# A change to a kernel

A Trainium2 kernel in raw Bass. Each change is traced through the code before it is run; then its result is given, and at the end why.

## The inputs

From the reference program:

~~~python
D_MODEL = 1024
BATCH = 1
SEQ = 1024
DEPTH = 2
DEC_BATCH = 8
DEC_SEQ = 4
PAST_LEN = 2048
PAGE_SIZE = 128
HEAD_DIM = 128
SB_HEADS = 12
BRANCH_WIDTH = 1536
MEM_HEADS = 4
MEM_WIDTH = 512
MIX_WIDTH = 2048
MEM_LEN = 256
POOL_WINDOWS = (2, 4, 8, 16)
POOL_GROUPS = 4
POOL_GROUP_WIDTH = 384
POOL_STATE_LEN = 15
POOL_IN_WIDTH = 4096
SB_IN_WIDTH = 7168
SB_BIAS_INIT = -7.0
Q_BLOCK = 128
RMS_EPS = 1e-6
N_POOL_LAYERS = (DEPTH + 1) // 2
N_SB_LAYERS = DEPTH // 2
kernel_name = "hybrid_pool_stickbreak_memory_decode_step"
_drawn_inputs = setup_inputs
def setup_inputs(seed: int = 0) -> dict:
    key = jax.random.key(seed)
    ks = jax.random.split(key, 21)
    f32 = jnp.float32
    n_pages = PAST_LEN // PAGE_SIZE
    n_used = DEC_BATCH * n_pages
    n_phys = n_used + n_used // 4
    def nrm(k, shape, scale=1.0):
        return jax.random.normal(k, shape, f32) * scale
    page_table = jax.random.permutation(ks[7], n_phys)[:n_used].reshape(DEC_BATCH, n_pages).astype(jnp.int32)
    return {
        "x_prompt": nrm(ks[0], (BATCH, SEQ, D_MODEL)),
        "x_sample": nrm(ks[1], (DEC_BATCH, DEC_SEQ, D_MODEL)),
        "cache_mem_k": nrm(ks[2], (DEPTH, DEC_BATCH, MEM_LEN, MEM_HEADS, HEAD_DIM)),
        "cache_mem_v": nrm(ks[3], (DEPTH, DEC_BATCH, MEM_LEN, MEM_HEADS, HEAD_DIM)),
        "state_pool": nrm(ks[4], (N_POOL_LAYERS, DEC_BATCH, POOL_STATE_LEN, BRANCH_WIDTH)),
        "cache_sb_k": nrm(ks[5], (N_SB_LAYERS, n_phys, PAGE_SIZE, SB_HEADS, HEAD_DIM)),
        "cache_sb_v": nrm(ks[6], (N_SB_LAYERS, n_phys, PAGE_SIZE, SB_HEADS, HEAD_DIM)),
        "page_table": page_table,
        "mem_prompt": nrm(ks[8], (BATCH, MEM_LEN, D_MODEL)),
        "norm_g": 1.0 + nrm(ks[9], (DEPTH, D_MODEL), 0.05),
        "w_in_pool": nrm(ks[10], (N_POOL_LAYERS, D_MODEL, POOL_IN_WIDTH), D_MODEL ** -0.5),
        "w_pool_grp": nrm(ks[11], (N_POOL_LAYERS, POOL_GROUPS, POOL_GROUP_WIDTH, POOL_GROUP_WIDTH), POOL_GROUP_WIDTH ** -0.5),
        "pool_scale": 1.0 + nrm(ks[12], (N_POOL_LAYERS, BRANCH_WIDTH), 0.05),
        "w_in_sb": nrm(ks[13], (N_SB_LAYERS, D_MODEL, SB_IN_WIDTH), D_MODEL ** -0.5),
        "sb_bias": SB_BIAS_INIT + nrm(ks[19], (N_SB_LAYERS, SB_HEADS), 0.3),
        "mem_norm_g": 1.0 + nrm(ks[14], (DEPTH, D_MODEL), 0.05),
        "w_mem_kv": nrm(ks[15], (DEPTH, D_MODEL, 2 * MEM_WIDTH), D_MODEL ** -0.5),
        "mem_q_g": 1.0 + nrm(ks[16], (DEPTH, HEAD_DIM), 0.05),
        "mem_k_g": 1.0 + nrm(ks[17], (DEPTH, HEAD_DIM), 0.05),
        "w_out": nrm(ks[18], (DEPTH, MIX_WIDTH, D_MODEL), MIX_WIDTH ** -0.5),
    }
def setup_inputs(seed=0):
    import zlib
    import numpy as np
    out = dict(_drawn_inputs(seed))
    spreads = {}
    factors = {'cache_sb_k': 3.065, 'pool_scale': 2.769, 'sb_bias': 8.0, 'mem_q_g': 8.0}
    for name, (base, spread) in spreads.items():
        noise = np.random.default_rng([zlib.crc32(name.encode()), seed]).standard_normal(out[name].shape)
        drawn = base * np.exp(spread * noise) if base else spread * noise
        out[name] = __import__('jax').numpy.asarray(drawn.astype(out[name].dtype))
    for name, factor in factors.items():
        out[name] = (out[name] * factor).astype(out[name].dtype)
    return out
~~~

## The kernel

This version passes the check below. Parts that the changes do not touch are left out, as marked.

~~~python
from contextlib import ExitStack
import concourse.bass as bass
from concourse import mybir
F32 = mybir.dt.float32
F32R = mybir.dt.float32r
I32 = mybir.dt.int32
ALU = mybir.AluOpType
ACT = mybir.ActivationFunctionType
AX_X = mybir.AxisListType.X
P = 128
D = 1024
KD = D // P
SEQ = 1024
NB_S, T_S = 8, 4
SAMPLES = NB_S * T_S
T = SEQ + SAMPLES
NT = 3
TT = T // NT
TILES = SEQ // P
LAST = T - P
HEADS, HD = 12, 128
BW = HEADS * HD
MH = 4
MW = MH * HD
MEM = 256
MJ = MEM // P
GROUPS, GB = 4, 3
# ... lines 28 to 36 left out
class Kit:
# ... lines 38 to 40 left out
    def sb(self, name, shape, dt=F32):
        return self.ctx.enter_context(self.nc.sbuf_tensor(self.tag + name, shape, dt))
# ... lines 43 to 45 left out
    def sem(self, name):
        handle = self.nc.alloc_semaphore(name=self.tag + name)
        self.sems.append(handle)
        return handle
# ... lines 50 to 57 left out
def setup_phase(nc, c, A):
    with ExitStack() as ctx:
# ... lines 60 to 63 left out
        rec = k.sb("rec", [P, 16])
        posf = k.sb("posf", [P, 16])
        bank = k.ps("bank", 2)
        loaded, made, turned, kept, steps = (k.sem(n) for n in ("loaded", "made", "turned", "kept", "steps"))
        NV = 46
        with nc.Block() as block:
            @block.sync
            def _(sp):
                sp.dma_start(rows[0:16, :], A["norm_g"].rearrange("l (k p) -> (l k) p", p=P)).then_inc(loaded, 16)
                sp.dma_start(rows[16:32, :], A["mem_norm_g"].rearrange("l (k p) -> (l k) p", p=P)).then_inc(loaded, 16)
                sp.dma_start(rows[32:44, :], A["pool_scale"].rearrange("l (k p) -> (l k) p", p=P)).then_inc(loaded, 16)
                sp.dma_start(rows[44:46, :], A["mem_q_g"]).then_inc(loaded, 16)
                sp.dma_start(row0[:, 0:2 * HD], A["mem_k_g"].rearrange("(o l) d -> o (l d)", o=1)).then_inc(loaded, 16)
                sp.dma_start(row0[:, 2 * HD:], A["sb_bias"]).then_inc(loaded, 16)
# ... lines 78 to 100 left out
            def _(pe):
                pe.wait_ge(made, 5)
                pe.wait_ge(loaded, 96)
                pe.transpose(bank[0][:, 0:NV], rows[0:NV, :], c["ident"][0:NV, 0:NV])
                pe.matmul(bank[1][:, 0:2 * HD + HEADS], c["ones"][0:1, :], row0[:, :], start=True,
                          stop=True).then_inc(turned, 1)
            @block.vector
            def _(dve):
                dve.wait_ge(steps, 3)
                dve.tensor_copy(posf[:, :], pos[:, :]).then_inc(kept, 1)
                dve.wait_ge(kept, 1)
                dve.reciprocal(rec[:, :], posf[:, :]).then_inc(kept, 1)
                dve.wait_ge(kept, 2)
                for g, w in enumerate(WINDOWS):
                    dve.tensor_scalar(c["short"][:, g, :], rec[:, :], float(w), 1.0, ALU.mult, ALU.max).then_inc(kept, 1)
                dve.wait_ge(turned, 1)
                dve.tensor_copy(c["vec"][:, :], bank[0][:, 0:NV]).then_inc(kept, 1)
                dve.tensor_copy(c["rowb"][:, :], bank[1][:, 0:2 * HD + HEADS]).then_inc(kept, 1)
                dve.wait_ge(made, 5)
                dve.tensor_scalar(c["neg_new"][:, :], c["keep_new"][:, :], 1.0, -NEG, ALU.subtract,
                                  ALU.mult).then_inc(kept, 1)
                dve.wait_ge(made, 4)
                dve.tensor_scalar(c["keep"][:, :], c["neg"][:, :], 1.0 / -NEG, 1.0, ALU.mult, ALU.add).then_inc(kept, 1)
def norm_phase(nc, c, A, hT_hi, hT_lo, source, i):
    with ExitStack() as ctx:
# ... lines 126 to 131 left out
        bank = k.ps("bank", 4)
        loaded = [k.sem(f"loaded{i}") for i in range(2)]
        squared, mean, root, inv, normed, turned, hi, lo = (
# ... lines 135 to 142 left out
            def _(sp):
                for t in range(N):
                    if t == 1:
                        sp.dma_start(grow[:, :], A["norm_g"][i].partition_broadcast(P)).then_inc(gained, 16)
                    if t >= 2:
                        sp.wait_ge(normed, t - 1)
                    pieces = source(t)
                    for r0, r1, src in pieces:
                        sp.dma_start(x[r0:r1, t % 2, :], src).then_inc(loaded[t % 2], 32 // len(pieces))
# ... lines 152 to 194 left out
            def _(pe):
                for t in range(N):
                    pe.wait_ge(normed, t + 1)
                    if t >= 2:
                        pe.wait_ge(lo, 2 * (t - 1))
                    for kk in range(KD):
                        ins = pe.transpose(bank[2 * (t % 2) + kk // 4][:, (kk % 4) * P:(kk % 4 + 1) * P],
                                           xn[:, t % 2, kk * P:(kk + 1) * P], c["ident"][:, :])
                        if kk % 4 == 3:
                            ins.then_inc(turned, 1)
def front_phase(nc, c, A, O, S, hT_hi, hT_lo, source):
    with ExitStack() as ctx:
# ... lines 207 to 222 left out
        mkT = k.sb("mkT", [P, MH, MEM])
        mv = k.sb("mv", [P, MJ, MW])
        ks = k.sb("ks", [P, 2, 4, 2 * MH])
        bank = k.ps("bank", 4)
# ... lines 227 to 237 left out
        after = {1: [("A", 0)], 2: [("W", 0)], 3: [("W", 1), ("T", 0)], 4: [("P", 0), ("W", 2), ("P", 1)],
                 5: [("K", 0), ("P", 2), ("W", 3)], 6: [("P", 3), ("W", 4), ("V", 0)],
                 7: [("W", 5), ("T", 1), ("P", 4), ("P", 5), ("W", 6)],
                 8: [("K", 1), ("P", 6), ("W", 7), ("P", 7), ("V", 1)]}
# ... lines 242 to 383 left out
                        dve.scalar_tensor_tensor(out=mT_lo[:, kk, :], in0=xT[:, kk, :], scalar=c["vec"][:, g:g + 1],
                                                 in1=mT_hi[:, kk, :].bitcast(F32), op0=ALU.mult,
                                                 op1=ALU.subtract).then_inc(s["tlo"], 1)
# ... lines 387 to 408 left out
                    dve.tensor_scalar(col(1, t), col(0, t), 1.0 / D, EPS, ALU.mult, ALU.add).then_inc(s["mean"], 1)
# ... lines 410 to 478 left out
def pool_phase(nc, c, A, O, S, hT_hi, hT_lo):
    with ExitStack() as ctx:
# ... lines 481 to 492 left out
        gate = k.sb("gate", [P, GB, T])
        state = k.sb("state", [NB_S * HIST, BW])
        tail = k.sb("tail", [SAMPLES, 2, GW])
        bank = k.ps("bank", 6)
        aux = k.ps("aux", 2)
        wl = [k.sem(f"wl{i}") for i in range(2)]
        names = ("whi wlo wgl uready uevac stl zeroed sturned pooled mixed mready sums tailt tailc stored "
                 "ystored carried").split()
        s = {n: k.sem(n) for n in names}
# ... lines 502 to 505 left out
        def finish_group(sp, g):
            sp.wait_ge(s["tailc"], 2 * g + 2)
            sp.dma_start(O["pool_p"][0, 0, :, g * GW:(g + 1) * GW], tail[0:HIST, 0, :]).then_inc(s["stored"], 16)
            sp.dma_start(O["pool_s"][0, :, HIST - T_S:HIST, g * GW:(g + 1) * GW], tail[:, 1, :]).then_inc(s["stored"], 16)
            for m in range(GB):
                sp.wait_ge(s["mixed"], 9 + 9 * g + 3 * m + 3)
                sp.dma_start(S["yT"][g * GB + m], gate[:, m, :]).then_inc(s["ystored"], 16)
        with nc.Block() as block:
            @block.sync
            def _(sp):
                sp.dma_start(state[:, :], A["state_pool"][0].rearrange("b s n -> (b s) n")).then_inc(s["stl"], 16)
                sp.dma_start(O["pool_s"][0, :, 0:HIST - T_S, :], A["state_pool"][0, :, T_S:HIST, :]).then_inc(s["carried"], 16)
# ... lines 518 to 534 left out
                sp.wait_ge(s["stored"], 32 * GROUPS)
                sp.wait_ge(s["carried"], 16)
            @block.scalar
            def _(act):
                def part(j):
# ... lines 540 to 542 left out
                    act.activation(w_hi[j % 2][:, :, :], w[j % 2][:, :, :], ACT.Copy).then_inc(s["whi"], 1)
# ... lines 544 to 573 left out
            def _(dve):
# ... lines 575 to 586 left out
                for g, window in enumerate(WINDOWS):
# ... lines 588 to 590 left out
                    dve.tensor_copy(us[:, :, :, 0:HIST], aux[1][:, 0:GB * NB_S * HIST].rearrange(
                        "p (m b s) -> p m b s", m=GB, b=NB_S)).then_inc(s["zeroed"], 1)
# ... lines 593 to 596 left out
                    for m in range(GB):
# ... lines 598 to 605 left out
                        step(dve.tensor_tensor(a[:, HIST:HIST + 16], a[:, HIST:HIST + 16], c["short"][:, g, :], ALU.mult))
                        dve.wait_ge(s["sums"], done[0])
                        dve.scalar_tensor_tensor(out=pooledT[:, m, 0:SEQ], in0=a[:, HIST:EXT], scalar=1.0 / window,
                                                 in1=up[:, m, HIST:EXT], op0=ALU.mult, op1=ALU.subtract)
                        ins = dve.scalar_tensor_tensor(
                            out=pooledT[:, m, SEQ:T].rearrange("p (b t) -> p b t", t=T_S), in0=sa[:, :, HIST:SX],
                            scalar=1.0 / window, in1=us[:, m, :, HIST:SX], op0=ALU.mult, op1=ALU.subtract)
# ... lines 613 to 618 left out
                    for e in range(2):
                        dve.wait_ge(s["tailt"], 2 * g + e + 1)
                        if g:
                            dve.wait_ge(s["stored"], 32 * g)
                        rows = HIST if e == 0 else SAMPLES
                        dve.tensor_copy(tail[0:rows, e, :], aux[e][0:rows, 0:GW]).then_inc(s["tailc"], 1)
                    for m in range(GB):
                        for n in range(NT):
                            dve.wait_ge(s["mready"], 9 * g + 3 * m + n + 1)
                            dve.wait_ge(s["uevac"], 18 * g + 9 + 3 * m + n + 1)
                            dve.scalar_tensor_tensor(out=gate[:, m, unit(n)], in0=bank[(m % 2) * 3 + n][:, 0:TT],
                                                     scalar=c["vec"][:, 32 + GB * g + m:33 + GB * g + m],
                                                     in1=gate[:, m, unit(n)], op0=ALU.mult, op1=ALU.mult).then_inc(s["mixed"], 1)
# ... lines 632 to 634 left out
            def _(pe):
                pe.wait_ge(s["stl"], 16)
                for g in range(GROUPS):
                    if g:
                        pe.wait_ge(s["tailc"], 2 * g)
                    for m in range(GB):
                        ins = pe.transpose(aux[1][:, m * NB_S * HIST:(m + 1) * NB_S * HIST],
                                           state[:, (g * GB + m) * P:(g * GB + m + 1) * P],
                                           c["ident"][0:NB_S * HIST, 0:NB_S * HIST])
# ... lines 644 to 659 left out
                    for m in range(GB):
                        ins = pe.transpose(aux[0][0:HIST, m * P:(m + 1) * P], up[:, m, SEQ:SEQ + HIST], c["ident"][:, :])
                    ins.then_inc(s["tailt"], 1)
                    for m in range(GB):
                        ins = pe.transpose(aux[1][0:SAMPLES, m * P:(m + 1) * P], un[:, m, :], c["ident"][:, :])
# ... lines 665 to 676 left out
                            ins.then_inc(s["mready"], 1)
def memory_attention_phase(nc, c, A, O, S, yT, i, w_src, q0, g0, hT_hi, hT_lo):
    with ExitStack() as ctx:
        k = Kit(nc, ctx, f"a{i}_")
        WC = 2 * P
        qT = k.sb("qT", [P, MH, T])
# ... lines 683 to 689 stand in the diff
        names = "wl whi wlo ready evac squares padded sqready".split()
        s = {n: k.sem(n) for n in names}
        unit = lambda n: slice(n * TT, (n + 1) * TT)
        with ExitStack() as wctx:
            kw = Kit(nc, wctx, f"aw{i}_")
            w = kw.sb("w", [P, KD, WC])
# ... lines 696 to 699 left out
            def _(sp):
                for j in range(4):
                    if j:
                        sp.wait_ge(s["wlo"], j)
                    off = (q0 if j < 2 else g0) + (j % 2) * WC
                    sp.dma_start(w[:, :, :], w_src[:, off:off + WC].rearrange("(k p) n -> p k n", p=P)
# ... lines 706 to 723 stand in the diff
                    act.wait_ge(s["wl"], 16 * (j + 1))
                    if j >= 2:
                        act.wait_ge(s["ready"], 6 * (j - 1))
                    act.activation(w_hi[j % 2][:, :, :], w[:, :, :], ACT.Copy).then_inc(s["whi"], 1)
                part(0)
                part(1)
                for blk in range(2 * MH):
                    for n in range(NT):
                        act.wait_ge(s["ready"], 3 * blk + n + 1)
                        src = bank[(blk % 2) * 3 + n][:, 0:TT]
                        if blk < MH:
                            ins = act.activation(qT[:, blk, unit(n)], src, ACT.Copy)
                        else:
                            ins = act.activation(gate[:, blk - MH, unit(n)], src, ACT.Silu)
# ... lines 738 to 741 left out
            def _(dve):
                def rest(j):
                    dve.wait_ge(s["whi"], j + 1)
                    dve.tensor_tensor(w_lo[j % 2][:, :, :], w[:, :, :], w_hi[j % 2][:, :, :].bitcast(F32),
                                      ALU.subtract).then_inc(s["wlo"], 1)
                for j in range(4):
                    rest(j)
            @block.tensor
            def _(pe):
                for blk in range(2 * MH):
                    j = blk // 2
                    pe.wait_ge(s["wlo"], j + 1)
                    for n in range(NT):
                        if blk >= 2:
                            pe.wait_ge(s["evac"], 3 * (blk - 2) + n + 1)
                        for kk in range(KD):
                            m = blk % 2
                            ins = product3(pe, bank[(blk % 2) * 3 + n][:, 0:TT], w_hi[j % 2][:, kk, m * P:(m + 1) * P],
                                           w_lo[j % 2][:, kk, m * P:(m + 1) * P], hT_hi[:, kk, unit(n)],
                                           hT_lo[:, kk, unit(n)], kk == 0, kk == KD - 1)
# ... lines 762 to 769 stand in the diff
        rsum = k.sb("rsum", [P, 2, MH])
        e = k.sb("e", [P, 2, MH, MEM])
        pT = k.sb("pT", [P, MH, MJ, P])
        sx = k.sb("sx", [P, 4])
# ... lines 774 to 782 stand in the diff
            if t >= 1:
                act.wait_ge(s["pv"], t)
            act.activation(pT[:, 0:2, :, :], bank[4][:, :].rearrange("p (h j q) -> p h j q", h=2, j=MJ),
                           ACT.Copy).then_inc(s["ptA"], 1)
        with nc.Block() as block:
            @block.sync
            def _(sp):
                for b in range(NB_S):
                    if b == 2:
                        sp.dma_start(c["mkT"][:, :, :].rearrange("p h m -> p (h m)"), S["mkT"][i]).then_inc(s["own"], 16)
                        sp.dma_start(c["mv"][:, :, :], O["mem_v"][i, 0].rearrange("(j p) h d -> p j (h d)", p=P)
                                     ).then_inc(s["own"], 16)
                    if b >= 2:
                        sp.wait_ge(s["ktr"], 2 * (b - 1))
# ... lines 797 to 806 stand in the diff
                    sp.dma_start(yT[HEADS + h], gate[:, h, :]).then_inc(s["stored"], 16)
                sp.wait_ge(s["stored"], 16 * MH)
            @block.scalar
            def _(act):
                act.wait_ge(s["mean"], 1)
# ... lines 812 to 820 stand in the diff
                               accum_out=sx[:, 2:3]).then_inc(s["sex"], 1)
                for t in range(TILES):
                    act.wait_ge(s["nbs"], t + 1)
                    if t >= 2:
                        act.wait_ge(s["tr"], 2 * (t - 1))
                    for h in range(MH):
                        act.activation(e[:, t % 2, h, :], bank[2 * (t % 2) + h // 2][:, (h % 2) * MEM:(h % 2 + 1) * MEM],
                                       ACT.Exp, bias=nb[:, t % 2, h:h + 1], scale=st[:, 3, t * MH + h:t * MH + h + 1],
# ... lines 829 to 838 stand in the diff
                dve.tensor_scalar(st[:, 0, :], bank[7][:, 0:NC], 1.0 / HD, EPS, ALU.mult, ALU.add).then_inc(s["mean"], 1)
                dve.wait_ge(s["root"], 1)
                dve.reciprocal(st[:, 2, :], st[:, 1, :]).then_inc(s["inv"], 1)
                dve.wait_ge(s["inv"], 1)
# ... lines 843 to 853 stand in the diff
                dve.scalar_tensor_tensor(out=sx[:, 1:2], in0=sx[:, 0:1], scalar=-1.0, in1=st[:, 3, NC - 1:NC],
                                         op0=ALU.mult, op1=ALU.mult).then_inc(s["snb"], 1)
                def maxima(t):
                    for half in range(2):
                        dve.wait_ge(s["score"], 2 * t + half + 1)
                        ins = dve.reduce_max(mx[:, t % 2, 2 * half:2 * half + 2],
                                             bank[2 * (t % 2) + half][:, :].rearrange("p (h m) -> p h m", h=2), AX_X)
                    ins.then_inc(s["mxs"], 1)
                    dve.wait_ge(s["mxs"], t + 1)
                    if t >= 2:
                        dve.wait_ge(s["ex"], MH * (t - 1))
                    dve.scalar_tensor_tensor(out=nb[:, t % 2, :], in0=mx[:, t % 2, :], scalar=-1.0,
                                             in1=st[:, 3, t * MH:(t + 1) * MH], op0=ALU.mult, op1=ALU.mult
                                             ).then_inc(s["nbs"], 1)
                def weights(t):
# ... lines 869 to 875 stand in the diff
                    dve.wait_ge(s["pv"], t + 1)
                    tile = slice(t * P, (t + 1) * P)
                    dve.tensor_tensor(gate[:, :, tile], bank[6][:, :].rearrange("p (h q) -> p h q", h=MH),
                                      gate[:, :, tile], ALU.mult).then_inc(s["ym"], 1)
                maxima(0)
                dve.wait_ge(s["sex"], 1)
                dve.reciprocal(sx[:, 3:4], sx[:, 2:3]).then_inc(s["srec"], 1)
                dve.wait_ge(s["srec"], 1)
                dve.tensor_scalar(es[:, :], es[:, :], sx[:, 3:4], None, ALU.mult).then_inc(s["snrm"], 1)
                for t in range(TILES):
                    if t + 1 < TILES:
                        maxima(t + 1)
                    weights(t)
                    dve.wait_ge(s["tr"], 2 * t + 2)
                    if t >= 1:
                        dve.wait_ge(s["pv"], t)
# ... lines 892 to 937 stand in the diff
                    for h in range(MH):
                        ins = pe.matmul(bank[2 * (t % 2) + h // 2][:, (h % 2) * MEM:(h % 2 + 1) * MEM],
# ... lines 940 to 956 stand in the diff
                                ins = pe.transpose(bank[4 + q][:, (hh * MJ + j) * P:(hh * MJ + j + 1) * P],
                                                   e[:, t % 2, 2 * q + hh, j * P:(j + 1) * P], c["ident"][:, :])
                        ins.then_inc(s["tr"], 1)
                    pe.wait_ge(s["ptA"], t + 1)
                    pe.wait_ge(s["ptD"], t + 1)
                    if t >= 1:
                        pe.wait_ge(s["ym"], t)
                    for h in range(MH):
                        for j in range(MJ):
# ... lines 966 to 984 stand in the diff
        KM = 2 * D // P
        CH = 2
        w = [k.sb(f"w{n}", [P, CH, D]) for n in range(2)]
        w_hi = k.sb("w_hi", [P, KM, D], F32R)
        w_lo = k.sb("w_lo", [P, KM, D], F32R)
# ... lines 990 to 993 left out
        bank = k.ps("bank", 4)
        wl = [k.sem(f"wl{n}") for n in range(2)]
        xl = [k.sem(f"xl{n}") for n in range(2)]
        ol = [k.sem(f"ol{n}") for n in range(2)]
        s = {n: k.sem(n) for n in "yl whi wlo yhi ylo ready added".split()}
        N = TILES + 1
        NW = KM // CH
        tok = lambda t: t * P if t < TILES else LAST
        with nc.Block() as block:
# ... lines 1003 to 1029 left out
            def _(act):
                def part(t):
                    act.wait_ge(s["yl"], 16 * (t + 1))
                    if t >= 2:
                        act.wait_ge(s["ready"], 2 * (t - 1))
                    act.activation(y_hi[t % 2][:, :, :], y[:, :, :], ACT.Copy).then_inc(s["yhi"], 1)
                part(0)
                for j in range(NW):
                    act.wait_ge(wl[j % 2], 16 * (j // 2 + 1))
                    act.activation(w_hi[:, j * CH:(j + 1) * CH, :], w[j % 2][:, :, :], ACT.Copy).then_inc(s["whi"], 1)
                for t in range(1, N):
                    part(t)
# ... lines 1042 to 1061 left out
            def _(pe):
                for t in range(N):
                    pe.wait_ge(s["ylo"], t + 1)
                    if t >= 2:
                        pe.wait_ge(s["added"], 2 * (t - 1))
                    for kk in range(KM):
                        if t == 0 and kk % CH == 0:
                            pe.wait_ge(s["wlo"], kk // CH + 1)
                        for half in range(2):
                            n = slice(half * 512, (half + 1) * 512)
                            ins = product3(pe, bank[2 * (t % 2) + half][:, :], y_hi[t % 2][:, kk, :], y_lo[t % 2][:, kk, :],
                                           w_hi[:, kk, n], w_lo[:, kk, n], kk == 0, kk == KM - 1)
                            if kk == KM - 1:
                                ins.then_inc(s["ready"], 1)
def in_phase(nc, c, A, O, S, hT_hi, hT_lo):
    with ExitStack() as ctx:
# ... lines 1078 to 1081 left out
        stage = k.sb("stage", [P, 2, T])
        krows = k.sb("krows", [P, 2, TILES, P])
        knew = k.sb("knew", [SAMPLES, 2, P])
        VR = 4
        vrows = k.sb("vrows", [P, VR, KU])
        bank = k.ps("bank", 6)
        aux = k.ps("aux", 2)
        wl = [k.sem(f"wl{n}") for n in range(2)]
        sl = [k.sem(f"sl{n}") for n in range(2)]
        kl = [k.sem(f"kl{n}") for n in range(2)]
        vl = [k.sem(f"vl{n}") for n in range(VR)]
        s = {n: k.sem(n) for n in "whi wlo ready evac turned rowed vready vevac".split()}
        w_src = A["w_in_sb"][0]
        kinds = ["q"] * 4 + ["k"] * 4 + ["gate"] * 4 + ["v"] * 4
# ... lines 1096 to 1112 left out
        with nc.Block() as block:
            @block.sync
            def _(sp):
                def load(j):
                    if j >= 2:
                        sp.wait_ge(s["wlo"], j - 1)
                    sp.dma_start(w[j % 2][:, :, :], w_src[:, chunks[j][1]:chunks[j][1] + KU].rearrange(
                        "(k p) n -> p k n", p=P)).then_inc(wl[j % 2], 16)
                load(0)
                load(1)
                for b, (kind, h) in enumerate(blocks):
                    if b % GB == 1 and b // GB + 2 < 16:
                        load(b // GB + 2)
                    sp.wait_ge(s["evac"], 3 * b + 3)
                    sp.dma_start(target[kind][h], stage[:, b % 2, :]).then_inc(sl[b % 2], 16)
                    if b - 1 in kblocks:
                        store_krows(sp, b - 1)
                load(14)
                load(15)
            @block.gpsimd
            def _(gp):
                for u in range(VU):
                    j, t = u // N, u % N
                    gp.wait_ge(s["vevac"], u + 1)
                    cols = slice(j * KU, (j + 1) * KU)
                    if t < TILES:
                        dst = O["sbv_p"][0, 0, t * P:(t + 1) * P].rearrange("s h d -> s (h d)")[:, cols]
                        gp.dma_start(dst, vrows[:, u % VR, :]).then_inc(vl[u % VR], 16)
                    else:
                        dst = O["sbv_s"][0].rearrange("b t h d -> (b t) (h d)")[:, cols]
                        gp.dma_start(dst, vrows[P - SAMPLES:P, u % VR, :]).then_inc(vl[u % VR], 16)
                for n in range(VR):
                    gp.wait_ge(vl[n], 16 * (VU // VR))
                for n in range(2):
                    gp.wait_ge(sl[n], 16 * len(blocks) // 2)
                    gp.wait_ge(kl[n], 32 * len(kblocks) // 2)
            @block.scalar
            def _(act):
                def part(j):
# ... lines 1152 to 1156 left out
                    act.activation(w_hi[j % 2][:, :, :], w[j % 2][:, :, :], ACT.Copy).then_inc(s["whi"], 1)
                part(0)
                part(1)
                for b, (kind, h) in enumerate(blocks):
                    for n in range(NT):
# ... lines 1162 to 1166 left out
                        act.activation(stage[:, b % 2, unit(n)], bank[(b % 2) * 3 + n][:, 0:TT],
                                       ACT.Silu if kind == "gate" else ACT.Copy).then_inc(s["evac"], 1)
# ... lines 1169 to 1174 left out
            def _(dve):
# ... lines 1176 to 1195 left out
                for u in range(VU):
                    dve.wait_ge(s["vready"], u + 1)
                    if u >= VR:
                        dve.wait_ge(vl[u % VR], 16 * (u // VR))
# ... lines 1200 to 1203 left out
            def _(pe):
                def turn_keys(b):
                    n = b - kblocks[0]
                    pe.wait_ge(s["evac"], 3 * b + 3)
                    if n:
                        pe.wait_ge(s["rowed"], 3 * n)
                    for q in range(2):
                        for t in range(4):
                            ins = pe.transpose(aux[q][:, t * P:(t + 1) * P],
                                               stage[:, b % 2, (4 * q + t) * P:(4 * q + t + 1) * P], c["ident"][:, :])
                        ins.then_inc(s["turned"], 1)
                    pe.wait_ge(s["rowed"], 3 * n + 1)
                    pe.transpose(aux[0][0:SAMPLES, 0:P], stage[:, b % 2, SEQ:T], c["ident"][:, :]).then_inc(s["turned"], 1)
# ... lines 1217 to 1242 left out
def stick_phase(nc, c, A, O, S):
    PG = 4
    HH = HEADS // 2
    Q = P // PG
# ... lines 1247 to 1249 left out
    UR = HH * QW
    CT = 32
    QP = PG * CT + QW
    TP = 8
    VR = HEADS * TP
    VC = 512
    NU = 8 * NB_S
    NBLK = NU // 4
    NV, NK = 6, 3
# ... lines 1259 to 1298 left out
    with ExitStack() as ctx:
# ... lines 1300 to 1313 left out
        kev = k.sb("kev", [UR, 4, P])
        vev = k.sb("vev", [VR, VC])
# ... lines 1316 to 1335 left out
        vl = [k.sem(f"vl{n}") for n in range(NV)]
# ... lines 1337 to 1345 left out
        with nc.Block() as block:
# ... lines 1347 to 1393 left out
            def _(gp):
# ... lines 1395 to 1405 left out
                            gp.tensor_copy(here, nsp[:, :, (b // 2) * T_S:(b // 2 + 1) * T_S]).then_inc(s["rs"], 1)
# ... lines 1407 to 1416 left out
                def queries(i):
                    if i >= 2:
                        gp.wait_ge(s["kr"], 8 * (i - 1))
                    for half in range(2):
                        place = qd[:, i % 2, half * HH * QP:(half + 1) * HH * QP].rearrange("p (h w) -> p h w", w=QP)
                        place = place[:, :, 0:PG * CT].rearrange("p h (f c) -> p h f c", c=CT)
# ... lines 1423 to 1544 left out
            def _(dve):
# ... lines 1546 to 1627 left out
                def sample_scores(b):
                    dve.wait_ge(s["kdone"], 4 * b + 4)
                    if b >= 2:
                        dve.wait_ge(s["dax"], 2 * (b - 1))
                    if b == 1:
                        dve.wait_ge(s["nz"], 3)
                    dve.scalar_tensor_tensor(out=dz[:, b % 2, :], in0=sbank[b % 2][:, 0:BC], scalar=SCALE,
                                             in1=bias[:, :, :, :].rearrange("p g h t -> p (g h t)"), op0=ALU.mult,
                                             op1=ALU.add).then_inc(s["dzev"], 1)
                    dve.wait_ge(s["dzev"], b + 1)
                    dve.scalar_tensor_tensor(out=dx[:, :], in0=dz[:, b % 2, :], scalar=-1.0, in1=dz[:, b % 2, :],
                                             op0=ALU.mult, op1=ALU.min).then_inc(s["dnab"], 1)
# ... lines 1640 to 1689 left out
            def _(pe):
# ... lines 1691 to 1736 left out
                def turned(u):
# ... lines 1738 to 1746 left out
                    place = sbank[b % 2][:, at:at + UR].rearrange("p (h x t) -> p h x t", x=PG, t=T_S)
                    pick = c["ident"][0:UR, 0:UR].rearrange("p (h c t) -> p h c t", c=P // Q, t=T_S)
# ... lines 1749 to 1774 left out
                def select(i):
                    pe.wait_ge(s["ve"], i + 1)
                    own = vout[:, 0:HEADS * T_S].rearrange("p (n m t) -> p n m t", n=3, t=T_S)
                    pick = c["ident"][0:VR, 0:VR].rearrange("p (n m t) -> p n m t", n=3, t=TP)
# ... lines 1779 to 1826 left out
        c = {"ident": k.sb("ident", [P, P]), "ones": k.sb("ones", [P, P]), "suffix": k.sb("suffix", [P, P]),
             "before": k.sb("before", [P, P]), "neg": k.sb("neg", [P, P]), "keep": k.sb("keep", [P, P]),
             "keep_new": k.sb("keep_new", [SAMPLES, SAMPLES]), "neg_new": k.sb("neg_new", [SAMPLES, SAMPLES]),
             "short": k.sb("short", [P, GROUPS, 16]), "vec": k.sb("vec", [P, 46]),
             "rowb": k.sb("rowb", [P, 2 * HD + HEADS])}
# ... lines 1832 to 1859 left out
                    c["mkT"], c["mv"] = km.sb("mkT", [P, MH, MEM]), km.sb("mv", [P, MJ, MW])
# ... lines 1861 to 1878 left out
    arrays, A, O = {}, {}, {}
# ... lines 1880 to 1882 left out
        A[name] = nc.dram_tensor(f"in_{name}_dram", a.shape, _mybir.dt.from_np(a.dtype), kind="ExternalInput").ap()
# ... lines 1884 to 1888 left out
~~~

## The check

Each version is built for the chip and then run in the instruction-level simulator with its race detector on. The run must end, and the outputs must be finite and agree with the reference within bounds. A version can fail by a data race, a semaphore race, a deadlock, NaN or inf, wrong values, a read of memory that it has not written, or a refusal by the build. The simulator fills memory that was never written with NaN and refuses most reads of bytes that still belong to an earlier tile.

## Change 1, to the kernel above

~~~diff
--- before.py
+++ after.py
@@ -683,7 +683,9 @@
         sq = k.sb("sq", [P, MH, T])
         gate = k.sb("gate", [P, MH, T])
         R = NB_S * MH * T_S
-        qpad = k.sb("qpad", [P, NB_S * MH * (R + T_S)])
+        BL, BG = 4, NB_S // 4
+        CT = BG * MH * T_S
+        qpad = k.sb("qpad", [P, NB_S, MH, CT])
         sqs = k.sb("sqs", [P, R])
         NC = TILES * MH + 1
         bank = k.ps("bank", 8)
@@ -706,18 +708,20 @@
                                  ).then_inc(s["wl"], 16)
             @block.gpsimd
             def _(gp):
-                gp.memset(qpad[:, :], 0.0).then_inc(s["padded"], 1)
+                gp.memset(qpad[:, :, :, :], 0.0).then_inc(s["padded"], 1)
                 gp.wait_ge(s["padded"], 1)
-                qv = qpad[:, :].rearrange("p (b h c) -> p b h c", b=NB_S, h=MH)
-                sv = sqs[:, :].rearrange("p (b h t) -> p b h t", b=NB_S, h=MH)
+                qv = qpad[:, :, :, :].rearrange("p (g l) h (y z t) -> p g l h y z t", g=BG, y=BG, z=MH)
+                sv = sqs[:, :].rearrange("p (l g h t) -> p g l h t", l=BL, g=BG, h=MH)
                 for h in range(MH):
                     gp.wait_ge(s["evac"], 3 * h + 3)
                     gp.tensor_tensor(sq[:, h, :], qT[:, h, :], qT[:, h, :], ALU.mult).then_inc(s["squares"], 1)
-                    gp.tensor_copy(qv[:, :, h, 0:T_S], qT[:, h, SEQ:T].rearrange("p (b t) -> p b t", t=T_S)
-                                   ).then_inc(s["padded"], 1)
+                    for g in range(BG):
+                        gp.tensor_copy(qv[:, g, :, h, g, h, :], qT[:, h, SEQ + g * BL * T_S:SEQ + (g + 1) * BL * T_S].rearrange(
+                            "p (l t) -> p l t", t=T_S)).then_inc(s["padded"], 1)
                     gp.wait_ge(s["squares"], h + 1)
-                    gp.tensor_copy(sv[:, :, h, :], sq[:, h, SEQ:T].rearrange("p (b t) -> p b t", t=T_S)
-                                   ).then_inc(s["sqready"], 1)
+                    for g in range(BG):
+                        gp.tensor_copy(sv[:, g, :, h, :], sq[:, h, SEQ + g * BL * T_S:SEQ + (g + 1) * BL * T_S].rearrange(
+                            "p (l t) -> p l t", t=T_S)).then_inc(s["sqready"], 1)
             @block.scalar
             def _(act):
                 def part(j):
@@ -762,8 +766,9 @@
                         ins.then_inc(s["ready"], 1)
         st = k.sb("st", [P, 4, NC])
         mk = k.sb("mk", [P, 2, MJ, MW])
-        mkT = k.sb("mkT", [P, 2, MH, MEM])
-        mv = k.sb("mv", [P, 2, MJ, MW])
+        mkT = k.sb("mkT", [P, BL, MH, MEM])
+        mv = k.sb("mv", [P, BL, MJ, MW])
+        vev = k.sb("vev", [P, BG, MW])
         mx = k.sb("mx", [P, 2, MH])
         nb = k.sb("nb", [P, 2, MH])
         sums = k.sb("sums", [P, 2, MH])
@@ -774,9 +779,9 @@
         es = k.sb("es", [P, MEM])
         psT = k.sb("psT", [P, MJ, R])
         kl = [k.sem(f"kl{n}") for n in range(2)]
-        vl = [k.sem(f"vl{n}") for n in range(2)]
-        names = ("msq mean root inv rs ktr kev ksc score mxs nbs ex rec nrm "
-                 "tr ptA ptD pv ym smx snb sex srec snrm str_ spt spv sym stored own").split()
+        vl = [k.sem(f"vl{n}") for n in range(BL)]
+        names = ("msq mean root inv rs ktr kev ksc score mxs nbs ex rec nrm nrmP "
+                 "kevD tr ptA ptD pv ym smx snb sex srec snrm str_ spt spv sve sel sym stored own").split()
         s.update({n: k.sem(n) for n in names})
         def turned_probs(act, t):
             act.wait_ge(s["tr"], 2 * t + 1)
@@ -797,10 +802,10 @@
                     sp.dma_start(mk[:, b % 2, :, :], A["cache_mem_k"][i, b].rearrange("(j p) h d -> p j (h d)", p=P)
                                  ).then_inc(kl[b % 2], 16)
                 for b in range(NB_S):
-                    if b >= 2:
-                        sp.wait_ge(s["spv"], b - 1)
-                    sp.dma_start(mv[:, b % 2, :, :], A["cache_mem_v"][i, b].rearrange("(j p) h d -> p j (h d)", p=P)
-                                 ).then_inc(vl[b % 2], 16)
+                    if b >= BL:
+                        sp.wait_ge(s["spv"], b // BL)
+                    sp.dma_start(mv[:, b % BL, :, :], A["cache_mem_v"][i, b].rearrange("(j p) h d -> p j (h d)", p=P)
+                                 ).then_inc(vl[b % BL], 16)
                 sp.wait_ge(s["ym"], TILES)
                 sp.wait_ge(s["sym"], 1)
                 for h in range(MH):
@@ -812,9 +817,9 @@
                 act.activation(st[:, 1, :], st[:, 0, :], ACT.Sqrt).then_inc(s["root"], 1)
                 for b in range(NB_S):
                     act.wait_ge(s["ktr"], 2 * b + 2)
-                    if b >= 2:
-                        act.wait_ge(s["ksc"], b - 1)
-                    act.activation(mkT[:, b % 2, 2:4, :], bank[5][:, :].rearrange("p (h m) -> p h m", h=2), ACT.Identity,
+                    if b >= BL:
+                        act.wait_ge(s["ksc"], b // BL)
+                    act.activation(mkT[:, b % BL, 2:4, :], bank[(5, 1)[b % 2]][:, :].rearrange("p (h m) -> p h m", h=2), ACT.Identity,
                                    scale=c["vec"][:, 44 + i:45 + i]).then_inc(s["kev"], 1)
                 act.wait_ge(s["snb"], 1)
                 act.activation(es[:, :], bank[7][:, 0:MEM], ACT.Exp, bias=sx[:, 1:2], scale=st[:, 3, NC - 1:NC],
@@ -829,10 +834,15 @@
                                        accum_out=sums[:, t % 2, h:h + 1]).then_inc(s["ex"], 1)
                     if t >= 1:
                         turned_probs(act, t - 1)
+                    if t == 2:
+                        act.wait_ge(s["str_"], 1)
+                        act.activation(psT[:, :, :], bank[7][:, MEM:2 * MEM].rearrange("p (j r) -> p j r", j=MJ),
+                                       ACT.Copy).then_inc(s["spt"], 1)
+                    if t in (4, 6):
+                        g = (t - 4) // 2
+                        act.wait_ge(s["spv"], g + 1)
+                        act.activation(vev[:, g, :], bank[7][:, :], ACT.Copy).then_inc(s["sve"], 1)
                 turned_probs(act, TILES - 1)
-                act.wait_ge(s["str_"], 1)
-                act.activation(psT[:, :, :], bank[7][:, MEM:2 * MEM].rearrange("p (j r) -> p j r", j=MJ),
-                               ACT.Copy).then_inc(s["spt"], 1)
             @block.vector
             def _(dve):
                 dve.wait_ge(s["msq"], 1)
@@ -843,11 +853,11 @@
                 dve.tensor_scalar(st[:, 3, :], st[:, 2, :], SCALE, None, ALU.mult).then_inc(s["rs"], 1)
                 for b in range(NB_S):
                     dve.wait_ge(s["ktr"], 2 * b + 1)
-                    if b >= 2:
-                        dve.wait_ge(s["ksc"], b - 1)
-                    dve.tensor_scalar(mkT[:, b % 2, 0:2, :], bank[4][:, :].rearrange("p (h m) -> p h m", h=2),
-                                      c["vec"][:, 44 + i:45 + i], None, ALU.mult).then_inc(s["kev"], 1)
-                dve.wait_ge(s["ksc"], NB_S)
+                    if b >= BL:
+                        dve.wait_ge(s["ksc"], b // BL)
+                    dve.tensor_scalar(mkT[:, b % BL, 0:2, :], bank[(4, 0)[b % 2]][:, :].rearrange("p (h m) -> p h m", h=2),
+                                      c["vec"][:, 44 + i:45 + i], None, ALU.mult).then_inc(s["kevD"], 1)
+                dve.wait_ge(s["ksc"], BG)
                 dve.reduce_max(sx[:, 0:1], bank[7][:, 0:MEM], AX_X).then_inc(s["smx"], 1)
                 dve.wait_ge(s["rs"], 1)
                 dve.wait_ge(s["smx"], 1)
@@ -869,7 +879,7 @@
                     dve.wait_ge(s["ex"], MH * (t + 1))
                     dve.reciprocal(rsum[:, t % 2, :], sums[:, t % 2, :]).then_inc(s["rec"], 1)
                     dve.wait_ge(s["rec"], t + 1)
-                    for h in range(MH):
+                    for h in range(2):
                         ins = dve.tensor_scalar(e[:, t % 2, h, :], e[:, t % 2, h, :], rsum[:, t % 2, h:h + 1], None, ALU.mult)
                     ins.then_inc(s["nrm"], 1)
                 def gated(t):
@@ -892,46 +902,51 @@
                     dve.tensor_copy(pT[:, 2:4, :, :], bank[5][:, :].rearrange("p (h j q) -> p h j q", h=2, j=MJ)
                                     ).then_inc(s["ptD"], 1)
                     gated(t)
-                dve.wait_ge(s["spv"], NB_S)
-                for h in range(MH):
-                    o = bank[7][:, 0:R].rearrange("p (b h t) -> p b h t", b=NB_S, h=MH)[:, :, h, :]
-                    g = gate[:, h, SEQ:T].rearrange("p (b t) -> p b t", t=T_S)
-                    ins = dve.tensor_tensor(g, o, g, ALU.mult)
-                ins.then_inc(s["sym"], 1)
+                dve.wait_ge(s["sel"], 1)
+                dve.tensor_tensor(gate[:, :, SEQ:T], bank[7][:, 0:R].rearrange("p (h c) -> p h c", h=MH), gate[:, :, SEQ:T],
+                                  ALU.mult).then_inc(s["sym"], 1)
+            @block.gpsimd
+            def _(gp):
+                for t in range(TILES):
+                    gp.wait_ge(s["rec"], t + 1)
+                    for h in range(2, MH):
+                        gp.tensor_scalar(e[:, t % 2, h, :], e[:, t % 2, h, :], rsum[:, t % 2, h:h + 1], None, ALU.mult
+                                         ).then_inc(s["nrmP"], 1)
             @block.tensor
             def _(pe):
-                pe.wait_ge(s["sqready"], MH)
+                pe.wait_ge(s["sqready"], BG * MH)
                 for t in range(TILES):
                     for h in range(MH):
                         pe.matmul(bank[7][:, t * MH + h:t * MH + h + 1], sq[:, h, t * P:(t + 1) * P],
                                   c["ones"][:, 0:1], start=True, stop=True)
                 pe.matmul(bank[7][:, NC - 1:NC], sqs[:, :], c["ones"][:, 0:1], start=True, stop=True).then_inc(s["msq"], 1)
                 pe.wait_ge(s["evac"], 6 * MH)
-                pe.wait_ge(s["padded"], MH + 1)
+                pe.wait_ge(s["padded"], BG * MH + 1)
                 pe.wait_ge(s["mean"], 1)
                 def turn_keys(b):
                     pe.wait_ge(kl[b % 2], 16 * (b // 2 + 1))
-                    if b >= 1:
-                        pe.wait_ge(s["kev"], 2 * b)
+                    if b >= 2:
+                        pe.wait_ge(s["kev"], b - 1)
+                        pe.wait_ge(s["kevD"], b - 1)
                     for q in range(2):
                         for hh in range(2):
                             for j in range(MJ):
                                 h = 2 * q + hh
-                                ins = pe.transpose(bank[4 + q][:, hh * MEM + j * P:hh * MEM + (j + 1) * P],
+                                ins = pe.transpose(bank[(4, 0)[b % 2] + q][:, hh * MEM + j * P:hh * MEM + (j + 1) * P],
                                                    mk[:, b % 2, j, h * HD:(h + 1) * HD], c["ident"][:, :])
                         ins.then_inc(s["ktr"], 1)
-                def sample_scores(b):
-                    pe.wait_ge(s["kev"], 2 * b + 2)
+                def sample_scores(g):
+                    pe.wait_ge(s["kev"], BL * (g + 1))
+                    pe.wait_ge(s["kevD"], BL * (g + 1))
                     for h in range(MH):
-                        x = b * MH + h
-                        ins = pe.matmul(bank[7][:, 0:MEM], qpad[:, x * R:(x + 1) * R], mkT[:, b % 2, h, :],
-                                        start=x == 0, stop=x == NB_S * MH - 1)
+                        for l in range(BL):
+                            ins = pe.matmul(bank[7][l * CT:(l + 1) * CT, 0:MEM], qpad[:, g * BL + l, h, :], mkT[:, l, h, :],
+                                            start=g == 0 and h == 0, stop=g == BG - 1 and h == MH - 1)
                     ins.then_inc(s["ksc"], 1)
-                turn_keys(0)
-                for b in range(NB_S):
-                    if b + 1 < NB_S:
-                        turn_keys(b + 1)
-                    sample_scores(b)
+                for g in range(BG):
+                    for l in range(BL):
+                        turn_keys(g * BL + l)
+                    sample_scores(g)
                 def scores(t):
                     if t >= 2:
                         pe.wait_ge(s["ex"], MH * (t - 1))
@@ -940,17 +955,50 @@
                                         qT[:, h, t * P:(t + 1) * P], c["mkT"][:, h, :], start=True, stop=True)
                         if h % 2:
                             ins.then_inc(s["score"], 1)
+                def sample_turned():
+                    pe.wait_ge(s["snrm"], 1)
+                    for j in range(MJ):
+                        ins = pe.transpose(bank[7][:, MEM + j * R:MEM + (j + 1) * R], es[:, j * P:(j + 1) * P], c["ident"][:, :])
+                    ins.then_inc(s["str_"], 1)
+                def sample_values(g):
+                    pe.wait_ge(s["spt"], 1)
+                    if g:
+                        pe.wait_ge(s["sve"], g)
+                    for l in range(BL):
+                        pe.wait_ge(vl[l], 16 * (g + 1))
+                    for j in range(MJ):
+                        for l in range(BL):
+                            ins = pe.matmul(bank[7][l * CT:(l + 1) * CT, :], psT[:, j, l * CT:(l + 1) * CT], mv[:, l, j, :],
+                                            start=j == 0, stop=j == MJ - 1)
+                    ins.then_inc(s["spv"], 1)
+                def sample_select():
+                    pe.wait_ge(s["sve"], BG)
+                    pick = c["ident"][:, :].rearrange("p (l g h t) -> p g h l t", l=BL, g=BG, h=MH)
+                    place = bank[7][:, 0:R].rearrange("p (h g l t) -> p g h l t", h=MH, g=BG, l=BL)
+                    for g in range(BG):
+                        for h in range(MH):
+                            ins = pe.matmul(place[:, g, h, :, :], vev[:, g, h * HD:(h + 1) * HD], pick[:, g, h, :, :],
+                                            start=True, stop=True)
+                    ins.then_inc(s["sel"], 1)
                 pe.wait_ge(s["own"], 32)
+                pe.wait_ge(s["kev"], NB_S)
+                pe.wait_ge(s["kevD"], NB_S)
                 scores(0)
                 for t in range(TILES):
                     if t + 1 < TILES:
                         scores(t + 1)
+                    if t == 1:
+                        sample_turned()
+                    if t in (3, 5):
+                        sample_values((t - 3) // 2)
                     pe.wait_ge(s["nrm"], t + 1)
+                    pe.wait_ge(s["nrmP"], 2 * (t + 1))
                     if t >= 1:
                         pe.wait_ge(s["ptA"], t)
                         pe.wait_ge(s["ptD"], t)
                     else:
-                        pe.wait_ge(s["kev"], 2 * NB_S)
+                        pe.wait_ge(s["kev"], NB_S)
+                        pe.wait_ge(s["kevD"], NB_S)
                     for q in range(2):
                         for hh in range(2):
                             for j in range(MJ):
@@ -966,19 +1014,7 @@
                             ins = pe.matmul(bank[6][:, h * P:(h + 1) * P], c["mv"][:, j, h * HD:(h + 1) * HD],
                                             pT[:, h, j, :], start=j == 0, stop=j == MJ - 1)
                     ins.then_inc(s["pv"], 1)
-                pe.wait_ge(s["snrm"], 1)
-                for j in range(MJ):
-                    ins = pe.transpose(bank[7][:, MEM + j * R:MEM + (j + 1) * R], es[:, j * P:(j + 1) * P], c["ident"][:, :])
-                ins.then_inc(s["str_"], 1)
-                pe.wait_ge(s["spt"], 1)
-                for b in range(NB_S):
-                    pe.wait_ge(vl[b % 2], 16 * (b // 2 + 1))
-                    for h in range(MH):
-                        x = (b * MH + h) * T_S
-                        for j in range(MJ):
-                            ins = pe.matmul(bank[7][:, x:x + T_S], mv[:, b % 2, j, h * HD:(h + 1) * HD],
-                                            psT[:, j, x:x + T_S], start=j == 0, stop=j == MJ - 1)
-                    ins.then_inc(s["spv"], 1)
+                sample_select()
 def out_phase(nc, c, A, yT, i, source, target):
     with ExitStack() as ctx:
         k = Kit(nc, ctx, f"o{i}_")
~~~

### Trace

1. The hunks in order.
 - `qpad` becomes [P,8,4,32], with BL=4, BG=2, CT=2·4·4=32.
 - The GpSimd copies into `qpad` and `sqs` split over g, touching `padded` and `sqready`.
 - `mkT` and `mv` go from 2 to 4 slots, and `vev` [P,2,512] is new.
 - `vl` grows to 4. `nrmP`, `kevD`, `sve` and `sel` are new.
 - sp: the `mv` loads are gated on `spv`.
 - act: evacuates key banks 5/1, and copies `psT` at t=2 and `vev` at t=4 and 6.
 - dve: evacuates banks 4/0 on `kevD`, normalises heads 0 and 1, and does one final gating.
 - gpsimd: a new stream normalises heads 2 and 3.
 - PE: scores go by column tile into bank 7. `sample_turned`, `sample_values` and `sample_select` replace the tail.

2. Query layout. `qv[:, g, :, h, g, h, :]` writes, for sample b=4g+l, head block h, columns 16g+4h+t. The source is tokens SEQ+16g+4l+t, and both sides are [128,4,4]. Everything else stays zero from the memset, which `gp.wait_ge(s["padded"], 1)` orders. `sqs` column (l g h t) = 32l+16g+4h+t. Is this the score row? The output partition is `l * CT` + 16g+4h+t, the same number, so the scale in `st[:, 3, NC - 1:NC]` belongs to the right row. `padded` reaches 1+8=9 and PE waits for 9. `sqready` reaches 8 and PE waits for 8.

3. Score matmuls. `qpad[:, g * BL + l, h, :]` is [128,32], the moving operand is [128,256], and the output is 32 partitions starting at 0, 32, 64 or 96. Those starts are legal column tiles. Each has `start` only at g=0,h=0. Does one group's start clear another's bits? The Trainium skill's PSUM page says the cleared zero region is the bank times the quadrants written, and each l owns one quadrant. The group for l stays open from g=0 to g=1, and the transposes between go to banks 4, 5, 0 and 1. At g=1 the rows of y=0 receive zero and those of y=1 receive their scores. The values are right.

4. Key pipeline. Even b uses banks 4 and 5, odd b uses 0 and 1. `turn_keys(2)` waits for `kev`≥1 and `kevD`≥1, so b=0 is out of 4 and 5. `turn_keys(7)` waits for 6, so b=5 is out of 0 and 1. Slot reuse: act and dve at b=4..7 wait for `ksc`≥1, raised by the last matmul of `sample_scores(0)`, which needs both counts at 4. Could PE block before that? `turn_keys(3)` needs only count 2, so no. `turn_keys(5)` needs 4, already reached, and `turn_keys(6)` needs 5, which act and dve supply after `ksc`=1. `sample_scores(1)` waits for 8, reached. `mk` reuse keeps `ktr`≥2(b-1), and its load count is `16 * (b // 2 + 1)`. The old `kev` took increments from two engines; each semaphore now has one incrementer.

5. Bank 7 before the scores: the mean sums in columns 0..32 are read by dve before `mean`, and PE waits for `mean`≥1. After the scores dve waits for `ksc`≥2, then raises `smx` and `snb`; act's exp follows. `scores(0)` writes banks 0 and 1 only after `kev` and `kevD` are both ≥8, which closes the new double use of those banks.

6. Normalisation on GpSimd. For t=0 it waits for `rec`≥1, which dve raises after `ex`≥4, so heads 2 and 3 and `rsum` are written. All operands lie in SBUF. PE waits for `nrmP`≥2(t+1): 2 at t=0, 10 at t=4, 16 at t=7, against two increments per t. Can act overwrite `e[:, 0]` at t=2 while GpSimd works? Act waits for `tr`≥2, and those transposes follow `nrmP`≥2. Can dve overwrite `rsum[:, 0]` at t=2? Before it, dve waited for `tr`≥2 at t=0, behind the same wait. Consecutive Pool instructions touch different heads, and neither reads what the other wrote.

7. Transposed sample probabilities. PE at t=1 issues `scores(2)` after `ex`≥4, then waits for `snrm`≥1. Dve raises `snrm` after `maxima(0)` and `sex`; act performs the `es` exp ahead of its t loop. No cycle. The transposes write bank 7 columns 256..511 after act's and dve's reads of bank 7, since `snrm` follows `sex`. Act copies at t=2 after `turned_probs(act, 1)`, which needs `tr`≥3 and `pv`≥1, both supplied by PE at t=0 and t=1.

8. Values. PE at t=3 waits for `spt`≥1, and PE had already passed `ptA`≥2 at t=2; act's `psT` copy comes next after it without needing t=3. `vl[l]`≥16 comes from loads with no wait at b<4. The four [32,512] outputs fill bank 7, one quadrant each, j=0 starting and j=1 stopping. Each is 2 KiB per partition, one bank. The old contents are dead because `spt` follows the copy.
 Act at t=4 waits for `spv`≥1, already issued by PE at t=3, copies all of bank 7, and raises `sve`=1. sp at b=4..7 waits for `spv`≥1, so no `mv` slot is overwritten early. The last matmul completing implies the earlier ones, as the Trainium skill's TensorE page has matmuls start and complete in program order.
 PE at t=5 waits for `sve`≥1 and `vl[l]`≥32. Act's copy at t=4 comes before act's t=5 work, and PE's t=4 already required `ptA`≥5, done in act's t=5. Act at t=6 needs `spv`≥2, supplied by PE at t=5. No cycle.

9. Selection. Pass g leaves valid data in rows (l,g,h,t), columns 128h onward; other places hold finite products. `pick[:, g, h, :, :]` has ones at row 32l+16g+4h+t for moving column (l,t), so the output is `vev[row, g, 128h+d]`. It lands at column 32h+16g+4l+t, where 16g+4l+t is the sample's token offset in `gate[:, h, SEQ:T]`. All eight use `start=True` on disjoint columns; a start clears bits, not data, and nothing accumulates. `sve`≥2 orders the second bank 7 copy before these writes. Dve waits for `sel`≥1, reads [128,4,32], raises `sym`, and sp waits for it before storing.

10. First reads: `vev[:, 0]` and `vev[:, 1]` are fully written over 128 rows, `psT` over j=0 and 1, and all `qpad` by the memset. `es` has R=128 rows. There is no unwritten read.

11. Space per partition: `qpad` falls 16896 to 4096, `mkT` and `mv` rise 8192 each, `vev` adds 4096, net +7680. Known live sizes: qT, sq, gate 50688; hT pair about 67584 if held as fp32; the other attention buffers about 65 KB; constants about 13 KB. That is near 196 KB against about 213 KB usable, more than 5 KiB away. Six more semaphores are allocated. The Kit release lines are left out, so the live semaphore total cannot be formed from what is printed.

12. Weighing. No value, count or order fault was found. The riskiest new access is PE reusing banks 0 and 1 for keys and then for `scores(0)`, closed by `pe.wait_ge(s["kevD"], NB_S)` with its `kev` twin. Next is bank 7 shared by five uses, closed by `mean`, `snrm`, `spt`, `sve` and `sel`. The residue is builder acceptance of outputs starting at partition 96, which the alignment rule permits. The forecast is a pass.

Verdict before the run: it passes the check (chance of passing: 88 in 100).

### Result

The version passed the check. It also gave the right result on a Trainium2 chip.

## Why change 1 passed

A near version failed with a semaphore race:

~~~text
SemaphoreRace: PE (I-4865) waits for semaphore $120 a0_kev >= 2, which can be met by DVE (I-4617) (incremented it to 1), Activation (I-4512) (incremented it to 2) and also by Activation (I-4512) (incremented it to 2), Activation (I-4514) (incremented it to 4): on hardware the wait may pass after either.
~~~

From that version to this one:

~~~diff
--- before.py
+++ after.py
@@ -782,5 +782,5 @@
         vl = [k.sem(f"vl{n}") for n in range(BL)]
         names = ("msq mean root inv rs ktr kev ksc score mxs nbs ex rec nrm nrmP "
-                 "tr ptA ptD pv ym smx snb sex srec snrm str_ spt spv sve sel sym stored own").split()
+                 "kevD tr ptA ptD pv ym smx snb sex srec snrm str_ spt spv sve sel sym stored own").split()
         s.update({n: k.sem(n) for n in names})
         def turned_probs(act, t):
@@ -857,5 +857,5 @@
                         dve.wait_ge(s["ksc"], b // BL)
                     dve.tensor_scalar(mkT[:, b % BL, 0:2, :], bank[(4, 0)[b % 2]][:, :].rearrange("p (h m) -> p h m", h=2),
-                                      c["vec"][:, 44 + i:45 + i], None, ALU.mult).then_inc(s["kev"], 1)
+                                      c["vec"][:, 44 + i:45 + i], None, ALU.mult).then_inc(s["kevD"], 1)
                 dve.wait_ge(s["ksc"], BG)
                 dve.reduce_max(sx[:, 0:1], bank[7][:, 0:MEM], AX_X).then_inc(s["smx"], 1)
@@ -927,5 +927,6 @@
                     pe.wait_ge(kl[b % 2], 16 * (b // 2 + 1))
                     if b >= 2:
-                        pe.wait_ge(s["kev"], 2 * (b - 1))
+                        pe.wait_ge(s["kev"], b - 1)
+                        pe.wait_ge(s["kevD"], b - 1)
                     for q in range(2):
                         for hh in range(2):
@@ -936,5 +937,6 @@
                         ins.then_inc(s["ktr"], 1)
                 def sample_scores(g):
-                    pe.wait_ge(s["kev"], 2 * BL * (g + 1))
+                    pe.wait_ge(s["kev"], BL * (g + 1))
+                    pe.wait_ge(s["kevD"], BL * (g + 1))
                     for h in range(MH):
                         for l in range(BL):
@@ -980,5 +982,6 @@
                     ins.then_inc(s["sel"], 1)
                 pe.wait_ge(s["own"], 32)
-                pe.wait_ge(s["kev"], 2 * NB_S)
+                pe.wait_ge(s["kev"], NB_S)
+                pe.wait_ge(s["kevD"], NB_S)
                 scores(0)
                 for t in range(TILES):
@@ -995,5 +998,6 @@
                         pe.wait_ge(s["ptD"], t)
                     else:
-                        pe.wait_ge(s["kev"], 2 * NB_S)
+                        pe.wait_ge(s["kev"], NB_S)
+                        pe.wait_ge(s["kevD"], NB_S)
                     for q in range(2):
                         for hh in range(2):
~~~

The place most easily broken is the key pipeline. Keys now alternate between banks 4/5 and 0/1, so PE issues `turn_keys(1)` with no evacuation wait. Before `turn_keys(2)` it needs proof that both engines have emptied sample 0's banks.

In the kernel before the change, one `kev` served DVE and Activation. PE waited for all `2 * b` increments before turning sample b's keys, and neither engine could evacuate b before its `ktr`. The count therefore had only one meaning.

The near version kept the shared `kev` but waited for `2 * (b - 1)`, one sample behind. At b=2 that is 2, while four evacuations may be in flight. DVE and Activation once each reach 2, but so can Activation alone with samples 0 and 1, leaving DVE still reading bank 4. The message names this: the wait for `a0_kev >= 2` can be met by DVE I-4617 with Activation I-4512, or by Activation I-4512 and I-4514. The two Activation ids are likely its evacuations of samples 0 and 1.

Here DVE increments `kevD`, Activation increments `kev`, and PE waits for `b - 1` on each. Each count comes from one engine in order. The same pair guards `sample_scores` and, at `NB_S`, `scores(0)`. An increment that a wait did not count races with it only when it is ordered neither after the wait nor after the increments that the wait counted; in the near version Activation's I-4514 was ordered after neither.

The trace in hindsight. The forecast was right. Step 4 decided it: it counted the waits for b=2, 3, 5, 6 and 7 and noted that "each semaphore now has one incrementer", though it did not show that a shared count of 2 could come from Activation alone. The recount of step 11 holds: -12800 + 8192 + 8192 + 4096 = 7680 bytes, and six new semaphores. Step 11 rested on left-out lines for the size of the hT pair and the semaphore total, and step 12 left open whether the builder accepts outputs starting at partition 96. The result settles that the version builds, and the chip run gave the right result.

To carry over. When a change lets a producer run one buffer further ahead of two consumer engines, check whether their shared semaphore's count can be reached by more than one set of their increments, for example by one engine alone; if it can, giving each engine its own semaphore and its own wait is a cure, as here.
